# A change to a kernel

A Trainium2 kernel in raw Bass. Each change is traced through the code before it is run; then its result is given, and at the end why.

## The inputs

From the reference program:

~~~python
D_MODEL = 1024
BATCH = 1
SEQ = 512
DEPTH = 1
GRID_W = 64
CTX_LEN = 256
EPS = 1e-6
NA_HEADS = 8
HEAD_DIM = 64
NA_WIDTH = NA_HEADS * HEAD_DIM
NA_ROWS = 8
NA_COLS = 16
ROPE_THETA = 10000.0
SSD_HEADS = 8
SSD_HEAD_DIM = 64
SSD_WIDTH = SSD_HEADS * SSD_HEAD_DIM
SSD_GROUPS = 2
SSD_STATE = 128
SSD_CONV = 3
SSD_CHUNK = 128
GN = SSD_GROUPS * SSD_STATE
XBC_WIDTH = SSD_WIDTH + 2 * GN
MIX_WIDTH = NA_WIDTH + SSD_WIDTH
IN_WIDTH = 3 * NA_WIDTH + SSD_WIDTH + XBC_WIDTH + 2 * SSD_HEADS
D_FF = 2816
FFN_CONV = 3
N_MIXERS = 2
ATT_Q_HEADS = 16
ATT_KV_HEADS = 4
ATT_GROUP = ATT_Q_HEADS // ATT_KV_HEADS
ATT_HEAD_DIM = 64
WINDOW = 128
ATT_BLOCK = 128
REL_BUCKETS = 32
REL_MAX_DIST = 128
RET_HEADS = 4
RET_QK_DIM = D_MODEL // RET_HEADS
RET_V_DIM = 2 * RET_QK_DIM
RET_CHUNK = 128
ROPE_BASE = 10000.0
FFN_HIDDEN = -(-8 * D_MODEL // (3 * 256)) * 256
_drawn_inputs = setup_inputs
def setup_inputs(seed=0):
    out = dict(first_inputs(seed))
    for name, value in second_inputs(seed + 1).items():
        if name != "x":
            out[name + "_2"] = value
    return out
def setup_inputs(seed=0):
    import zlib
    import numpy as np
    out = dict(_drawn_inputs(seed))
    spreads = {}
    factors = {'ctx': 17.372,
     'rpb': 7.085,
     'ssd_conv_b': 8.0,
     'ssd_d': 8.0,
     'ffn_conv_b': 8.0,
     'att_sink_2': 8.0,
     'mix_norm_pre_2': 4.493,
     'mix_norm_post_2': 3.291,
     'ffn_norm_pre_2': 3.019,
     'ffn_norm_post_2': 4.415,
     'c_ctx': 5.075}
    for name, (base, spread) in spreads.items():
        noise = np.random.default_rng([zlib.crc32(name.encode()), seed]).standard_normal(out[name].shape)
        drawn = base * np.exp(spread * noise) if base else spread * noise
        out[name] = __import__('jax').numpy.asarray(drawn.astype(out[name].dtype))
    for name, factor in factors.items():
        out[name] = (out[name] * factor).astype(out[name].dtype)
    return out
~~~

## The kernel

This version passes the check below. Parts that the changes do not touch are left out, as marked.

~~~python
from contextlib import ExitStack
import concourse.bass as bass
import numpy as np
from concourse import mybir
ALU = mybir.AluOpType
ACT = mybir.ActivationFunctionType
F32 = mybir.dt.float32
F32R = mybir.dt.float32r
AX_X = mybir.AxisListType.X
P = 128
D = 1024
DC = D // P
S = 512
CTX = 256
ROWS = 8
EPS = 1e-6
# ... lines 17 to 26 left out
B_QKV, B_O, B_UP2, B_DOWN2, B_END = 49, 55, 59, 81, 92
KINDS = [("k", j) for j in range(4)] + [("v", j) for j in range(4)] + [("xs", j) for j in range(4)] \
    + [("b", 0), ("b", 1), ("c", 0), ("c", 1)] + [("z", j) for j in range(3)] + [("q", j) for j in range(4)] + [("z", 3)]
COLS = {"q": 0, "k": 512, "v": 1024, "z": 1536, "xs": 2048, "b": 2560, "c": 2816}
N_CTX = 14
DT_COL = 3072
KEY_COL = [0, 8, 24, 32]
VARIANT = [0, 1, 1, 2]
VAR_AT = [16, 8, 0]
WT = 48
PCOL, _at = {}, 0
for _n, _w in [("norm1", 8), ("norm2", 8), ("final", 8), ("mixpre", 8), ("mixpost", 8), ("ffnpre", 8),
               ("ffnpost", 8), ("ssdnorm", 4), ("conv", 32), ("d", 4), ("fconv", 4 * FC), ("adab", 48),
               ("adab2", 48), ("cvec", 16), ("c2", 8), ("sink", 16), ("dtb", 16), ("alog", 16), ("relb", 16)]:
    PCOL[_n] = (_at, _w)
# ... lines 42 to 48 stand in the diff
ARENA = 28672
A_HCTX, A_ACC1, A_VT, A_VCT, A_XSCT, A_BCT = 0, 2048, 6144, 8192, 9216, 10240
A_KT, A_KCT, A_X, A_XST, A_BT, A_CT, A_COS, A_SIN, A_TMP = 10752, 12800, 13824, 17920, 19968, 20992, 22016, 22528, 23040
A_QT, A_ZT, A_CON2, A_HCH = 13824, 25088, 17920, 13824
A_VCTX, A_VKEY, A_DTRAW, A_XTOK, A_BTOK, A_ROW1 = 0, 2048, 1024, 6144, 27136, 27136
A_PROB, A_PT = [9216, 9728, 10240, 1024], [23552, 22016]
A_HIN, A_XW, A_STATE, A_XDT, A_CS, A_CB, A_E = 2048, [23040, 24576], 1024, 0, 10240, 14336, 22016
A_XR, A_HID, A_ROW2, A_T, A_SQ = 0, 4096, 15360, 21504, 23552
A2_PT, A2_BIAS, A2_Q, A2_K, A2_PROB = 2048, 5120, 8192, 16384, 20480
A_PROW, A_TURN, A_XN, A_JUNK, A_XRT = 0, 2048, 16384, 20480, 24576
A_OVER = 8192
A_ASIDE = {57: 0, 58: 4096, 90: 8192, 91: 12288}
class Chain:
    def __init__(self, eng, sem):
        self.eng, self.sem, self.n, self.turn = eng, sem, 0, 0
# ... lines 64 to 72 left out
def build(nc, T):
    es = ExitStack()
    with es:
        def sb(name, shape, dt=F32):
            return es.enter_context(nc.sbuf_tensor(name, shape, dt))
        def sem(name):
            return es.enter_context(nc.semaphore(name))
        ps = [es.enter_context(nc.psum_tensor(f"bank{i}", [P, 512], F32)) for i in range(8)]
        w_raw = [sb(f"w_raw{s}", [P, BLK]) for s in range(2)]
        w_hi = [sb(f"w_hi{s}", [P, BLK], F32R) for s in range(2)]
        w_lo = [sb(f"w_lo{s}", [P, BLK], F32R) for s in range(2)]
        h_hi = sb("h_hi", [P, DC, S], F32R)
        h_lo = sb("h_lo", [P, DC, S], F32R)
        ada = sb("ada_ring", [P, 2 * BLK])
        par = sb("params", [P, NPAR])
        con = sb("constants", [P, NCON])
        wdt = sb("w_dt", [P, DC * 16])
# ... lines 90 to 96 stand in the diff
        over = sb("arena_rounded", [P, 16384], F32R)
        sb("arena_end", [P, ARENA - A_OVER - 16384])
        def view(tensor, at, *dims):
            v = tensor[:, at:at + int(np.prod(dims))]
            if len(dims) == 2:
                return v.rearrange("p (a b) -> p a b", b=dims[1])
            if len(dims) == 3:
                return v.rearrange("p (a b c) -> p a b c", b=dims[1], c=dims[2])
            return v
        def view4(tensor, at, a, b, c):
            return tensor[:, at:at + a * b * c].rearrange("p (a b c) -> p a b c", b=b, c=c)
        def A(at, *dims):
            return view(arena, at, *dims)
        def par_(name, rows=P):
            return par[0:rows, PCOL[name][0]:PCOL[name][0] + PCOL[name][1]]
        def con_(name):
            return con[:, CCOL[name][0]:CCOL[name][0] + CCOL[name][1]]
# ... lines 114 to 119 stand in the diff
        mod2 = view(small, 104, 48)
        silu_c2, gain3, gain4 = view(small, 152, DC), view(small, 160, DC), view(small, 168, DC)
        post1, post2 = view(small, 176, DC), view(small, 184, DC)
        neg_max, row_sum, row_inv, sink_e = (view(small, 192 + 16 * k, 16) for k in range(4))
        neg_a = small[:, 368:384]
        neg_sink, sink_in, ctx_top = view(small, 256, 16), view(small, 272, 16), view(small, 288, 16)
        dtok = view(small, 520, 6, 32)
        cscol = view(small, 712, 2, 48)
        tmp48 = view(small, 808, 2, 48)
        wend = view(small, 904, 2, 48)
        par_in, con_in, x_in, ctx_in, wdt_in, x_again, cs_in, con2_in = map(sem, (
            "par_in", "con_in", "x_in", "ctx_in", "wdt_in", "x_again", "cs_in", "con2_in"))
        raw_in = [sem(f"raw_in{s}") for s in range(2)]
        ada_in = [sem(f"ada_in{s}") for s in range(2)]
# ... lines 134 to 138 left out
        ctx_done, ctx_free = sem("ctx_done"), sem("ctx_free")
# ... lines 140 to 146 left out
        dt_done, dt_act, dt_dve = sem("dt_done"), sem("dt_act"), sem("dt_dve")
# ... lines 148 to 162 left out
                                              "ptr", "pt_act", "pt_dve", "pv", "ohi", "olo")}
        sd = {n: sem(f"ssd_{n}") for n in ("tr", "tok", "cs", "col", "wend", "xw", "st", "stf", "cb", "cbf", "bc",
                                           "diff", "dmin", "dexp", "e", "bcf", "m", "y", "yf", "yz", "sq", "mean", "root", "yn", "hi", "lo")}
        brow_dram = nc.dram_tensor("bias_rows", (16, 512), F32, kind="Internal").ap()
        copies_dram = nc.dram_tensor("bias_copies", (16, P, 512), F32, kind="Internal").ap()
        block = es.enter_context(nc.Block())
        row_slot = [ada[:, 0:BLK], ada[:, BLK:], A(A_ACC1, BLK), A(A_ACC1 + BLK, BLK)]
        X, XR, HC = A(A_X, DC, S), A(A_XR, DC, S), A(A_HCTX, DC, CTX)
        row1, row2 = A(A_ROW1, 1024), A(A_ROW2, 1024)
        HID = A(A_HID, FC, S)
        q1, kT, kcT, vcT = view4(arena, A_QT, 4, 2, S), A(A_KT, 4, S), A(A_KCT, 4, CTX), A(A_VCT, 4, CTX)
        xsT, xscT, bT, bcT, cT, zT = (A(A_XST, 4, S), A(A_XSCT, 4, CTX), A(A_BT, 2, S), A(A_BCT, 2, CTX),
                                      A(A_CT, 2, S), A(A_ZT, 4, S))
        vkey, vctx, xtok, btok = A(A_VKEY, 8, 512), A(A_VCTX, 2, 512), A(A_XTOK, 6, 512), A(A_BTOK, 6, 256)
# ... lines 177 to 183 stand in the diff
        aside = {b: (over[:, at:at + BLK], over[:, at + BLK:at + 2 * BLK]) for b, at in A_ASIDE.items()}
        def high_aside(act, b):
            act.wait_ge(raw_in[b % 2], 16 * (b // 2 + 1))
            nc.scalar.activation(aside[b][0], w_raw[b % 2][:], ACT.Copy).then_inc(hi_done, 1)
        def low_aside(pool, b):
            pool.wait_ge(hi_done, b + 1)
            for q in range(4):
                part = slice(q * 512, q * 512 + 512)
                last = nc.gpsimd.tensor_tensor(aside[b][1][:, part], w_raw[b % 2][:, part], aside[b][0][:, part], ALU.subtract)
            last.then_inc(lo_done, 1)
        def load_ada(eng, src, c, off=0):
            eng.wait_ge(ada_used, c - 1 + off)
            s = c % 2
            eng.dma_start(ada[:, s * BLK:(s + 1) * BLK], src).then_inc(ada_in[s], 16)
# ... lines 198 to 202 left out
        def high(act, b, off=0, used=None):
# ... lines 204 to 206 left out
            nc.scalar.activation(w_hi[b % 2][:], w_raw[b % 2][:], ACT.Copy).then_inc(hi_done, 1)
        def low(pool, b, off=0, used=None):
# ... lines 209 to 211 left out
            for q in range(4):
                part = slice(q * 512, q * 512 + 512)
                last = nc.gpsimd.tensor_tensor(w_lo[b % 2][:, part], w_raw[b % 2][:, part], w_hi[b % 2][:, part], ALU.subtract)
            last.then_inc(lo_done, 1)
        def chunk_products(b, ft, bank, k, first=0, final=DC - 1):
            hi, lo = (w[b % 2][:, :].rearrange("p (f k n) -> p f k n", f=2, k=DC) for w in (w_hi, w_lo))
            for m, (w, x) in enumerate(((hi, h_hi), (hi, h_lo), (lo, h_hi))):
# ... lines 219 to 241 left out
        def down_products(pe, b, off, gslot, bank_free=None):
            pe.wait_ge(lo_done, b + 1 + off)
            hi, lo = (w[b % 2][:, :].rearrange("p (k f n) -> p k f n", k=2, f=DC) for w in (w_hi, w_lo))
            def product(k, f):
                for m, (w, x) in enumerate(((hi, h_hi), (hi, h_lo), (lo, h_hi))):
# ... lines 247 to 263 left out
        def row_product(w, slot, k, t, h, start, stop):
            part, cols = slice(t * P, t * P + P), slice(512 * h, 512 * h + 512)
            for m, (x, n) in enumerate(((h_hi, 0), (h_lo, 0), (h_hi, 1))):
# ... lines 267 to 286 left out
        def squares(act, r, c, src, buf, n=S, scale=1.0):
# ... lines 288 to 291 left out
        def add_squares(dve, r, c, buf, n=S):
# ... lines 293 to 303 left out
        def mean(pe, r, buf, bank, n=S):
            pe.wait_ge(sq_used, 8 * r + 8)
            s = buf[:, 2, 0:n] if r != 1 else tmp[:, 3, 0:n]
            for t in range(n // P):
                last = nc.tensor.matmul(ps[bank][:, t:t + 1], s[:, t * P:(t + 1) * P], con_("mean")[:, 0:1], start=True, stop=True)
            last.then_inc(mean_done, 1)
        def mean_head(pe, r, buf, bank):
            pe.wait_ge(sq_used, 8 * r + 7)
            for t in range(4):
                nc.tensor.matmul(ps[bank][:, t:t + 1], buf[:, 2, t * P:(t + 1) * P], con_("mean")[:, 0:1], start=t == 0, stop=False)
        def mean_last(pe, r, buf, bank):
            pe.wait_ge(sq_done, 8 * r + 8)
            for t in range(4):
                last = nc.tensor.matmul(ps[bank][:, t:t + 1], buf[:, 1, t * P:(t + 1) * P], con_("mean")[:, 0:1], start=False, stop=t == 3)
# ... lines 318 to 320 left out
        def sqrt_table():
            nc.scalar.activation(warm, con_("eps"), ACT.Sqrt)
        def root(act, r, bank, n=S, eps="eps"):
            act.wait_ge(mean_done, r + 1)
            nc.scalar.activation(rcol[r], ps[bank][:, 0:n // P], ACT.Sqrt, bias=con_(eps)).then_inc(root_done, 1)
# ... lines 326 to 328 left out
        def spread(pe, r, bank, n=S, of=None):
            if of is None:
                pe.wait_ge(scale_done, r + 1)
            col = rcol[r] if of is None else of
            for t in range(n // P):
                last = nc.tensor.matmul(ps[bank][:, t * P:(t + 1) * P], col[:, t:t + 1].to_broadcast([P, P]), ident, start=True, stop=True)
            return last
        def affine(act, m, gain, shift, xn, hb, aside=None, turned=None):
            for c in range(DC):
# ... lines 338 to 340 left out
                if c == 0 and m in (1, 2):
                    nc.scalar.activation(h_hi[:, c, :], src, ACT.Identity, bias=shift(c), scale=gain(c)).then_inc(aff_done, 1)
                    continue
                nc.scalar.activation(h_hi[:, c, :], src, ACT.Identity, bias=shift(c), scale=gain(c))
# ... lines 345 to 350 left out
        def normalise(dve, link, m, src, xn, hb, bank, gain, shift, aside=None):
            for c in range(DC + 1):
# ... lines 353 to 360 left out
                if c >= 1:
                    dve.wait_ge(aff_done, 8 * m + c)
                    nc.vector.tensor_tensor(h_lo[:, c - 1, :], hb[:, (c - 1) % 2, :], h_hi[:, c - 1, :],
                                            ALU.subtract).then_inc(h_low, 1)
                if c == 4 and aside:
                    aside()
        SQ1, SQ2, SQF = A(A_TMP, 3, 512), A(A_SQ, 3, 512), view(ada, 0, 3, 512)
# ... lines 368 to 374 left out
        wdt_ready, hctx_scaled, xr_done, v2_done, v2_free, mod2_ready, wdt_h = map(sem, (
            "wdt_ready", "hctx_scaled", "xr_done", "v2_done", "v2_free", "mod2_ready", "wdt_h"))
# ... lines 377 to 400 left out
        def attention1_pe(pe, turns):
# ... lines 402 to 409 left out
            def turn(G, odd):
# ... lines 411 to 416 left out
                for kb in range(4):
                    part = slice(kb * 128, (kb + 1) * 128)
                    last = nc.tensor.transpose(ps[TURN1[u % 4]][:, part], prob1[u % 4][:, part], ident)
# ... lines 420 to 441 left out
        def out1(G, odd):
            j, t = G // 4, G % 4
            rows, at = slice(64 * odd, 64 * odd + 64), 128 * odd
            hi, lo = (h[rows, j:j + 1, :].rearrange("p a (r t c) -> p (a t) r c", r=ROWS, t=4)[:, t] for h in (h_hi, h_lo))
            return hi, lo, ps[7][rows, at:at + 128].rearrange("p (r c) -> p r c", r=ROWS)
        def attention1_act(act, turns):
# ... lines 448 to 455 left out
            def copy(G, odd):
# ... lines 457 to 462 left out
                nc.scalar.activation(pt1[G % 2][:, :, 128 * odd:128 * odd + 128],
                                     ps[TURN1[u % 4]][:, :].rearrange("p (k q) -> p k q", k=4), ACT.Copy).then_inc(s["pt"], 1)
            def out_high(G):
                act.wait_ge(s["pv"], G + 1)
                for odd in range(2):
                    hi, lo, src = out1(G, odd)
                    nc.scalar.activation(hi, src, ACT.Copy).then_inc(s["ohi"], 1)
# ... lines 470 to 479 left out
        def attention1_dve(dve, turns):
            s = at1
            def top(G, odd):
                j, t, u = G // 4, G % 4, 2 * G + odd
                local = ps[SCORE1[u % 3]][:, 0:256].rearrange("p (r c) -> p r c", r=ROWS)
                at, col = VAR_AT[VARIANT[t]], slice(u % 16, u % 16 + 1)
                dve.wait_ge(s["scores"], u + 1)
                nc.vector.tensor_tensor(local, local, mask[:, VARIANT[t]], ALU.add).then_inc(s["top"], 1)
                nc.vector.tensor_reduce(ctx_top[:, col], ps[SCORE1[u % 3]][:, 256:512], AX_X, ALU.min).then_inc(s["top"], 1)
                dve.wait_ge(s["top"], 2 * u + 2)
                nc.vector.tensor_tensor_reduce(out=local, in0=local, in1=bias_w[:, :, 2 * j + odd, at:at + 32], scale=-1.0,
                                               scalar=ctx_top[:, col], op0=ALU.add, op1=ALU.min,
                                               accum_out=neg_max[:, col]).then_inc(s["nmax"], 1)
# ... lines 493 to 496 left out
            def out_low(G):
                for odd in range(2):
                    dve.wait_ge(s["ohi"], 2 * G + odd + 1)
                    hi, lo, src = out1(G, odd)
                    nc.vector.tensor_tensor(lo, src, hi, ALU.subtract).then_inc(s["olo"], 1)
            for G in turns:
# ... lines 503 to 509 left out
                if G in (5, 7, 9, 11):
# ... lines 511 to 514 left out
                    last = nc.vector.tensor_tensor(w_lo[1][:, part], w_raw[1][:, part], w_hi[1][:, part], ALU.subtract)
# ... lines 516 to 524 left out
        q2, k2 = view(over, A2_Q - A_OVER, QH, 512), view4(over, A2_K - A_OVER, 4, 2, 512)
        b2 = view4(arena, A2_BIAS, 2, 4, 384)
        prob2, pt2 = A(A2_PROB, 8, 384), view4(arena, A2_PT, 2, 3, 512)
        vt2, vtok2 = view(ada, 0, 2, 512), view4(ada, 1024, 4, 4, 64)
# ... lines 529 to 538 left out
        def attention2_pe(pe, ahead):
# ... lines 540 to 549 left out
            def turn(G, hq):
# ... lines 551 to 556 left out
                for kb in range(hi - lo):
                    part = slice(kb * 128, (kb + 1) * 128)
                    last = nc.tensor.transpose(ps[hq][:, part], prob2[:, (4 * G + hq) % 8, part], ident)
# ... lines 560 to 603 left out
        def attention2_act(act, ahead):
# ... lines 605 to 614 left out
            def copy(G, hq):
# ... lines 616 to 621 left out
                nc.scalar.activation(pt2[:, G % 2, 0:n, place2(hq):place2(hq) + 128],
                                     ps[hq][:, 0:128 * n].rearrange("p (k q) -> p k q", k=n), ACT.Copy).then_inc(s["pt_act"], 1)
            def out_high(G):
                act.wait_ge(s["pv"], G + 1)
                nc.scalar.activation(out2(G, h_hi), ps[7][:, 0:256].rearrange("p (a n) -> p a n", a=2), ACT.Copy).then_inc(s["ohi"], 1)
# ... lines 627 to 661 left out
        def attention2_dve(dve, link, ahead):
# ... lines 663 to 684 left out
            def out_low(G):
                dve.wait_ge(s["ohi"], G + 1)
                nc.vector.tensor_tensor(out2(G, h_lo), ps[7][:, 0:256].rearrange("p (a n) -> p a n", a=2), out2(G, h_hi), ALU.subtract)\
# ... lines 688 to 730 left out
        def attention2_pool(pool):
            s = at2
            for G in range(NG):
# ... lines 734 to 740 left out
                if G in (8, 9, 10, 11):
# ... lines 742 to 744 left out
                    last = nc.gpsimd.tensor_tensor(w_lo[0][:, part], w_raw[0][:, part], w_hi[0][:, part], ALU.subtract)
# ... lines 746 to 749 left out
        decay = [view(ada, 1024 * u, 8, 128) for u in range(4)]
# ... lines 751 to 755 left out
        y_sq = ysq_buf[:, :].rearrange("p (f n) -> p f n", f=4)
        ORDER = [[4, 5, 0, 1, 2], [5, 4, 3, 2, 1]]
        AFTER = [[None, 0, 1, 2, 3], [None, 3, 2, 1, 0]]
        tri = [trif, trib]
# ... lines 760 to 791 left out
        def ssd_pe(pe):
# ... lines 793 to 801 left out
            def sums(c):
# ... lines 803 to 808 left out
                for d in range(2):
# ... lines 810 to 812 left out
                    for h in range(HEADS):
                        col = dtok[:, c, 16 + 8 * d + h:17 + 8 * d + h]
                        last = nc.tensor.matmul(ps[1 + 2 * d + h // 4][:, (h % 4) * 128:(h % 4 + 1) * 128],
                                                col.to_broadcast([P, P]), tri[d], start=True, stop=True)
# ... lines 817 to 836 left out
            def y_mean(c):
                pe.wait_ge(sd["sq"], c + 1)
                for f in range(4):
                    last = nc.tensor.matmul(ps[7][:, c:c + 1], y_sq[:, f, :], con_("mean512")[:, 0:1], start=f == 0, stop=f == 3)
                last.then_inc(sd["mean"], 1)
# ... lines 842 to 863 left out
        def y_spread(pe):
            pe.wait_ge(sd["root"], 2)
            for t in range(4):
                last = nc.tensor.matmul(ps[7][:, t * P:(t + 1) * P], y_root[:, t:t + 1].to_broadcast([P, P]), ident, start=True, stop=True)
            last.then_inc(sd["root"], 1)
        def ssd_act(act):
# ... lines 870 to 889 left out
            act.wait_ge(sd["mean"], 4)
            nc.scalar.activation(y_root, ps[7][:, 0:4], ACT.Sqrt, bias=con_("eps")).then_inc(sd["root"], 1)
            for hp in range(4):
                act.wait_ge(sd["yn"], hp + 1)
                nc.scalar.activation(h_hi[:, 4 + hp, :], xsT[:, hp, :], ACT.Copy).then_inc(sd["hi"], 1)
        def y_squares(act, c):
            act.wait_ge(sd["yz"], c + 1)
            if c:
                act.wait_ge(sd["mean"], c)
            nc.scalar.activation(y_sq, chunk_of(xsT, c), ACT.Square).then_inc(sd["sq"], 1)
        def ssd_dve(dve, link):
# ... lines 901 to 914 left out
            def exponents(n):
# ... lines 916 to 928 left out
                for half in range(2):
                    col = cscol[:, d, c * 8 + 4 * half:c * 8 + 4 * half + 4].unsqueeze(2).to_broadcast([P, 4, 128])
                    last = nc.vector.tensor_tensor(decay[n % 4][:, 4 * half:4 * half + 4, :],
                                                   ps[1 + 2 * d + half][:, :].rearrange("p (h i) -> p h i", h=4), col, ALU.subtract)
# ... lines 933 to 960 left out
            for hp in range(5):
# ... lines 962 to 964 left out
                if hp:
                    dve.wait_ge(sd["hi"], hp)
                    nc.vector.tensor_tensor(h_lo[:, 3 + hp, :], xsT[:, hp - 1, :], h_hi[:, 3 + hp, :], ALU.subtract)\
                        .then_inc(sd["lo"], 1)
        @block.sync
        def _(sp):
            sp.dma_start(par[:], T["par"]).then_inc(par_in, 16)
            for k in range(8):
# ... lines 973 to 975 left out
                if k == 1:
                    sp.dma_start(con[:], T["con"]).then_inc(con_in, 16)
                    sp.dma_start(wdt[:], T["wdt"]).then_inc(wdt_in, 16)
                if k == 3:
                    sp.dma_start(X, T["x"].rearrange("p (c n) -> p c n", c=DC)).then_inc(x_in, 16)
                if k == 5:
                    sp.dma_start(HC, T["ctx"].rearrange("p (c n) -> p c n", c=DC)).then_inc(ctx_in, 16)
# ... lines 983 to 986 left out
            sp.dma_start(arena[:, A_COS:A_COS + 1024], T["cs"]).then_inc(cs_in, 16)
            sp.wait_ge(h_low, 8)
            sp.dma_start(arena[0:32, A_CON2:A_CON2 + 1024], T["con2"]).then_inc(con2_in, 16)
# ... lines 990 to 1038 left out
                    load_block(sp, 59 + u, 2 * i)
            load_block(sp, 91)
            for t in range(4):
                sp.wait_ge(add_left, 4 + t + 1)
                sp.dma_start(T["out"][:, t, 0:512], XRT[:, t, 0:512]).then_inc(out_done, 16)
                sp.wait_ge(add_right, 4 + t + 1)
                sp.dma_start(T["out"][:, t, 512:D], XRT[:, t, 512:D]).then_inc(out_done, 16)
            sp.wait_ge(out_done, 16 * 8)
        @block.gpsimd
        def _(pool):
            def lows(b0, blocks):
                with pool.Fori(0, blocks // 2) as i:
                    low(pool, b0, 2 * i)
                    low(pool, b0 + 1, 2 * i)
            low(pool, 0)
# ... lines 1054 to 1060 stand in the diff
            attention1_pool(pool)
            ssd_pool()
            lows(B_OUT + 2, 32)
            def plain_sum(f):
                pool.wait_ge(sqf_done, f + 1)
                if f == 0:
                    nc.gpsimd.tensor_copy(SQF[:, 2, :], SQF[:, 0, :]).then_inc(sqf_used, 1)
                else:
                    pool.wait_ge(sqf_used, f)
                    nc.gpsimd.tensor_tensor(SQF[:, 2, :], SQF[:, 2, :], SQF[:, f % 2, :], ALU.add).then_inc(sqf_used, 1)
            low(pool, B_DOWN + 8)
            low(pool, B_DOWN + 9)
            for f in range(3):
                plain_sum(f)
            low(pool, B_DOWN + 10)
# ... lines 1076 to 1098 left out
        def _(pe):
            pe.wait_ge(silu_done, 1)
            for k in range(8):
# ... lines 1102 to 1105 left out
                if k == 5:
                    pe.wait_ge(con_in, 16)
                    mean(pe, 0, SQ1, 4)
                if k == 6:
                    spread(pe, 0, 4).then_inc(scale_out, 1)
            mean(pe, 1, SQ1, 5, CTX)
            pe.wait_ge(row_out, 1)
            rows = A(A_ACC1, 2048)
            for f in range(16):
                last = nc.tensor.transpose(ps[6][:, 2 * f:2 * f + 2], rows[0:2, f * 128:(f + 1) * 128], ident[0:2, 0:2])
            last.then_inc(modt_done, 1)
            spread(pe, 1, 5, CTX).then_inc(scale_out, 1)
            for k in range(DC):
                last = nc.tensor.matmul(ps[2 + k // 4][:, k % 4 * P:(k % 4 + 1) * P], silu_c[:, k, 0:1].to_broadcast([P, P]), ident,
                                        start=True, stop=True)
            last.then_inc(row1_done, 1)
            def ctx_product(n, off=0):
# ... lines 1123 to 1125 left out
                for k in range(DC):
                    if n == 0 and k % 2 == 0:
                        pe.wait_ge(hctx_low, k // 2 + 1)
                    for m, (w, x) in enumerate(((hi, hc_hi), (hi, hc_lo), (lo, hc_hi))):
                        last = nc.tensor.matmul(ps[4 + n % 2][:, 0:CTX], w[:, n % 2, k, :], x[:, k, :], start=k == 0 and m == 0, stop=k == DC - 1 and m == 2)
                last.then_inc(ctx_done, 1)
# ... lines 1132 to 1158 left out
            def turn_group(k):
                if k >= 2:
                    pe.wait_ge(tr_out, k - 1)
                if k == 0:
                    pe.wait_ge(tile_free, 8)
                    pe.wait_ge(brow_sb, 1)
                if k == 8:
                    pe.wait_ge(tap_silu, TAPS_OF_XS)
                if k == 12:
                    pe.wait_ge(dt_act, 1)
                if k == 16:
                    pe.wait_ge(tap_silu, TAPS_OF_BCT)
                for m, src in enumerate(TR[k][0]):
                    last = nc.tensor.transpose(ps[6 + k % 2][:, m * 128:(m + 1) * 128], src, ident)
                last.then_inc(tr_done, 1)
            def dt_products():
# ... lines 1175 to 1191 stand in the diff
                nc.tensor.matmul(ps[5][:, 0:48], trif, dtok[:, :, 16:24], start=True, stop=True)
                nc.tensor.matmul(ps[5][:, 48:96], trib, dtok[:, :, 24:32], start=True, stop=True)
                nc.tensor.matmul(ps[5][:, 96:192], ones, dtok[:, :, 16:32], start=True, stop=True).then_inc(sd["cs"], 1)
            for n in range(4, 22):
                w_in_tile(n, ctx=n < N_CTX)
                for k in TR_AFTER.get(n, ()):
                    turn_group(k)
                if n == 15:
                    dt_products()
                elif n == 16:
                    turn_dt()
                elif n == 18:
                    dt_sums()
            pe.wait_ge(tile_free, 20)
# ... lines 1206 to 1269 left out
            for k in range(DC):
                last = nc.tensor.matmul(ps[5 + k // 4][:, k % 4 * P:(k % 4 + 1) * P], silu_c2[:, k:k + 1].to_broadcast([P, P]), ident,
# ... lines 1272 to 1288 left out
            for t in range(4):
                last = nc.tensor.matmul(ps[4][:, 4 + t:5 + t], SQF[:, 2, t * P:(t + 1) * P], con_("mean")[:, 0:1], start=True, stop=True)
# ... lines 1291 to 1298 left out
            def turn_residual(f):
# ... lines 1300 to 1302 left out
                for t in range(4):
                    last = nc.tensor.transpose(ps[(4, 5, 7, 6)[f % 4]][:, t * P:(t + 1) * P], XR[:, f, t * P:(t + 1) * P], ident)
# ... lines 1305 to 1313 left out
            for j in range(4):
                pe.wait_ge(xrt_out, (5, 6, 8, 8)[j])
                for f in range(4):
                    at = 4 * (j % 2) + f
                    last = nc.tensor.matmul(ps[4 + j][:, f * P:(f + 1) * P], (post1, post2)[j // 2][:, at:at + 1].to_broadcast([P, P]), ident,
# ... lines 1319 to 1323 left out
            for t in range(4):
                for f in range(2):
                    at = (t % 2) * 256 + f * 128
                    last = nc.tensor.transpose(ps[4 + t // 2][:, at:at + 128], vt2[:, f, t * 128:(t + 1) * 128], ident)
# ... lines 1328 to 1352 left out
            def turn_normed(f, ts):
                for t in ts:
                    last = nc.tensor.transpose(ps[4 + f % 4][:, t * P:(t + 1) * P], XN[:, t, f * P:(f + 1) * P], ident)
# ... lines 1356 to 1419 left out
        def _(act):
# ... lines 1421 to 1427 left out
            for c in range(DC):
                squares(act, 1, c, HC[:, c, :], SQ1, CTX)
            act.wait_ge(con_in, 16)
            root(act, 0, 4)
            nc.scalar.activation(final_eps, par_("final"), ACT.Square).then_inc(root_final, 1)
            act.wait_ge(root_final, 1)
            nc.scalar.activation(final_eps, final_eps, ACT.Sqrt, bias=con_("eps")).then_inc(root_final, 1)
            high(act, 0)
            high(act, 1)
            act.wait_ge(ada_used, 8)
            for j in range(4):
                last = nc.scalar.activation(A(A_ACC1, 2048)[0:2, j * 512:(j + 1) * 512], ps[j][0:2, :], ACT.Copy)
            last.then_inc(row_out, 1)
            root(act, 1, 5, CTX)
# ... lines 1442 to 1448 stand in the diff
                act.wait_ge(hctx_high, 2 * c + 1)
                nc.scalar.activation(HC[:, c, :], HC[:, c, :], ACT.Identity, bias=mod1[:, c, 1:2],
                                     scale=gain1[:, c, 1:2]).then_inc(hctx_high, 1)
            taps = 0
            for n, (kind, j) in enumerate(KINDS):
                if n == 5:
                    load_ada(act, T["ada1"][10], 10)
                if 5 <= n < 15:
                    c = 2 * n + 1 if n < 9 else n + 9
                    load_ada(act, T["ada1"][c], c)
                if n == 8:
                    act.wait_ge(brow_out, 16)
                if kind in ("xs", "b", "c"):
                    m = {"xs": 0, "b": 4, "c": 6}[kind] + j
                    todo = [({"xs": xsT, "b": bT, "c": cT}[kind], ps[n % 4][:, :], tmp[:, 2, :], half_used, tile_free)]
                    if n < N_CTX:
                        todo.append(({"xs": xscT, "b": bcT}[kind], ps[4 + n % 2][:, 0:CTX], tmp[:, 3, 0:CTX], ctx_done, ctx_free))
                    for dst, src, buf, made, summed in todo:
                        act.wait_ge(made, n + 1)
                        if taps:
                            act.wait_ge(tap_silu, taps)
                        taps += 1
                        nc.scalar.activation(buf, src, ACT.Identity, bias=conv[:, 3, m:m + 1],
                                             scale=conv[:, 1, m:m + 1]).then_inc(tap_done, 1)
                        act.wait_ge(summed, n + 1)
                        nc.scalar.activation(dst[:, j, :], buf, ACT.Silu).then_inc(tap_silu, 1)
                if kind == "v":
                    act.wait_ge(half_used, n + 1)
                    act.wait_ge(tile_free, n)
                    for t in range(4):
                        last = nc.scalar.activation(v_win[t][:, j, :].rearrange("p (r c) -> p r c", r=ROWS),
                                                    tokens(ps[n % 4][:, :], KEY_COL[t], 32), ACT.Copy)
# ... lines 1481 to 1488 stand in the diff
                    nc.scalar.activation(dt_col[1], dt_col[1], ACT.Exp).then_inc(dt_act, 1)
                    act.wait_ge(dt_dve, 3)
                    nc.scalar.activation(dt_col[3], dt_col[2], ACT.Ln).then_inc(dt_act, 1)
                if n == 23:
                    attention1_act(act, range(1, 2))
                if kind == "z":
                    act.wait_ge(half_used, n + 1)
                    act.wait_ge(tile_free, n)
                    nc.scalar.activation(zT[:, j, :], ps[n % 4][:, :], ACT.Silu).then_inc(tile_free, 1)
                if kind == "q":
                    act.wait_ge(half_used, n + 1)
                    act.wait_ge(tile_free, n - 1)
                    act.wait_ge(tap_silu, taps)
                    for q in range(4):
                        to, of = slice(32 * q, 32 * q + 32), slice(32 * (q ^ 1), 32 * (q ^ 1) + 32)
                        last = nc.scalar.activation(tmp[to, 2 + j % 2, :], ps[n % 4][of, :], ACT.Copy)
                    last.then_inc(rot_done, 1)
                for k in TR_AFTER.get(n, ()):
# ... lines 1507 to 1509 left out
                    nc.scalar.activation(TR[k][1], ps[6 + k % 2][:, :], ACT.Copy).then_inc(tr_out, 1)
# ... lines 1511 to 1514 left out
                if kind == "q" and j == 1:
                    act.wait_ge(sd["col"], 1)
# ... lines 1517 to 1537 left out
            def glu(b0, f0, conv_taps, n):
# ... lines 1539 to 1542 left out
                for t in range(2):
                    act.wait_ge(low_chunks_read, n)
                    nc.scalar.activation(h_hi[:, 2 * t:2 * t + 2, :], HID[:, 2 * t:2 * t + 2, :], ACT.Copy).then_inc(g_hi, 1)
                gate(b0, f0, conv_taps, 21)
            def hidden_high(chunk, slot):
                nc.scalar.activation(h_hi[:, slot:slot + 2, :], HID[:, chunk, :], ACT.Copy).then_inc(g_hi, 1)
# ... lines 1549 to 1579 left out
            for k in range(2):
                act.wait_ge(row2_done, 1)
                nc.scalar.activation(row2[:, 512 * k:512 * k + 512], ps[5 + k][:, :], ACT.Copy).then_inc(row2_out, 1)
# ... lines 1583 to 1602 left out
            root(act, 3, 4, eps="epseps")
            high(act, B_QKV + 1)
            act.wait_ge(mod2_ready, 1)
            def residual_root():
                act.wait_ge(res_mean, 1)
                nc.scalar.activation(res_col, ps[4][:, 4:8], ACT.Sqrt, bias=con_("eps")).then_inc(res_root, 1)
            affine(act, 2, lambda c: gain3[:, c:c + 1], lambda c: mod2[:, c:c + 1], XN2, HB2, residual_root)
            def qk_highs(n):
                act.wait_ge(half_used, 2 * B_QKV + n + 1)
                if n < 2:
                    for k in range(4):
                        to, of = slice(64 * (k % 2), 64 * (k % 2) + 64), slice(64 * (k // 2), 64 * (k // 2) + 64)
                        last = nc.scalar.activation(k2[to, 2 * n + k // 2, 0, :], ps[n % 4][of, :], ACT.Copy)
                else:
                    for k in range(2):
                        last = nc.scalar.activation(q2[0:64, 2 * (n - 4) + k, :], ps[n % 4][64 * k:64 * k + 64, :], ACT.Copy, scale=0.125)
# ... lines 1619 to 1623 left out
            def residual_rows(f):
                act.wait_ge(xrt_ps, f + 1)
                nc.scalar.activation(XRT[:, :, f * P:(f + 1) * P], ps[(4, 5, 7, 6)[f % 4]][:, :].rearrange("p (t n) -> p t n", t=4), ACT.Copy)\
# ... lines 1627 to 1637 left out
            for j in range(4):
                act.wait_ge(prow_ps, j + 1)
                nc.scalar.activation(prow[j // 2][:, 512 * (j % 2):512 * (j % 2) + 512], ps[4 + j][:, :], ACT.Copy).then_inc(prow_out, 1)
# ... lines 1641 to 1654 left out
            def y_statistic(q, t):
                squared = junk if q < 4 else junk_end
                for h in range(2):
                    act.wait_ge(o_done, 2 * q + h + 1)
                    col = 2 * t + h
                    nc.scalar.activation(squared[:, h, :], ps[col][:, :], ACT.Square, accum_out=y_part[:, col:col + 1]).then_inc(o_sq, 1)
# ... lines 1661 to 1664 left out
            def x_statistic(t):
# ... lines 1666 to 1672 left out
                nc.scalar.activation(XN[:, t, 512:D], XRT[:, t, 512:D], ACT.Copy, scale=x_inverse[:, t:t + 1]).then_inc(xn_right, 1)
# ... lines 1674 to 1698 left out
        def _(dve):
# ... lines 1700 to 1726 left out
            for c in range(DC):
                add_squares(dve, 1, c, SQ1, CTX)
# ... lines 1729 to 1736 left out
            nc.vector.scalar_tensor_tensor(out=gain1, in0=mod1[:, 8:16, :], scalar=1.0,
                                           in1=par_("norm1").unsqueeze(2).to_broadcast([P, 8, 2]), op0=ALU.add,
                                           op1=ALU.mult).then_inc(mod_ready, 1)
            for c in range(DC):
                dve.wait_ge(aff_done, c + 1)
                nc.vector.tensor_tensor(h_lo[:, c, :], HB1[:, c % 2, :], h_hi[:, c, :], ALU.subtract).then_inc(h_low, 1)
                if c == 1:
                    dve.wait_ge(scale_out, 2)
                    nc.vector.tensor_tensor(HC, HC, ps[5][:, 0:CTX].unsqueeze(1).to_broadcast([P, DC, CTX]), ALU.mult).then_inc(hctx_scaled, 1)
                if c in (3, 5):
                    k = (c - 3) // 2
                    dve.wait_ge(row1_done, 1)
                    nc.vector.tensor_copy(row1[:, 512 * k:512 * k + 512], ps[2 + k][:, :]).then_inc(row1_out, 1)
            for c in range(0, DC, 2):
# ... lines 1751 to 1757 stand in the diff
                if turned is not None:
                    dve.wait_ge(rot_done, turned + 1)
                nc.vector.scalar_tensor_tensor(out=tmp[:, 0, :], in0=src[:, :], scalar=scale, in1=cosT, op0=ALU.mult, op1=ALU.mult)
                if turned is None:
                    for q in range(4):
                        to, of = slice(32 * q, 32 * q + 32), slice(32 * (q ^ 1), 32 * (q ^ 1) + 32)
                        last = nc.vector.scalar_tensor_tensor(out=tmp[to, 1, :], in0=src[of, :], scalar=scale, in1=sinT[to],
                                                              op0=ALU.mult, op1=ALU.mult)
                    link(last)
                    nc.vector.tensor_tensor(dst, tmp[:, 0, :], tmp[:, 1, :], ALU.add).then_inc(tile_free, 1)
                    return
                link(nc.vector.scalar_tensor_tensor(out=tmp[:, 1, :], in0=tmp[:, 2 + turned % 2, :], scalar=scale, in1=sinT,
                                                    op0=ALU.mult, op1=ALU.mult))
                for odd in range(2):
# ... lines 1772 to 1775 left out
            def dt_step(j):
                r = dt_col
                if j == 0:
# ... lines 1779 to 1782 left out
                    dve.wait_ge(dt_act, 3)
# ... lines 1784 to 1786 left out
                    nc.vector.tensor_tensor(r[1], r[1], r[3], ALU.subtract).then_inc(dt_dve, 1)
                elif j == 1:
                    dve.wait_ge(dt_dve, 3)
                    dve.wait_ge(dt_act, 4)
# ... lines 1791 to 1797 left out
                elif j == 2:
# ... lines 1799 to 1801 left out
                    for d in range(2):
                        last = nc.vector.tensor_tensor(tmp48[:, d, :].rearrange("p (c h) -> p c h", c=6), tot[:, d],
                                                       cscol[:, d, :].rearrange("p (c h) -> p c h", c=6), ALU.subtract)
                    last.then_inc(sd["col"], 1)
            taps = 0
            for n, (kind, j) in enumerate(KINDS):
# ... lines 1808 to 1810 left out
                bank, cbank = ps[n % 4], ps[4 + n % 2][:, 0:CTX]
                if n and kind != "v":
                    dve.wait_ge(tile_free, n)
                if n < N_CTX and kind in "kv":
                    dve.wait_ge(ctx_done, n + 1)
# ... lines 1816 to 1829 left out
                elif kind in ("xs", "b", "c"):
# ... lines 1831 to 1833 left out
                    outer_taps(tmp[:, 2, :], bank, conv, slice(m, m + 1), S, tile_free)
                    if n < N_CTX:
                        taps += 1
                        dve.wait_ge(tap_done, taps)
                        outer_taps(tmp[:, 3, 0:CTX], cbank, conv, slice(m, m + 1), CTX, ctx_free)
# ... lines 1839 to 1872 left out
            def hidden_low(n, chunk, slot):
                dve.wait_ge(g_hi, n)
                nc.vector.tensor_tensor(h_lo[:, slot:slot + 2, :], HID[:, chunk, :], h_hi[:, slot:slot + 2, :], ALU.subtract)\
                    .then_inc(g_split, 1)
            def gated(u, i=0):
                j, buf, bank = 2 * i + u, HB2[:, u % 2, :], 2 * (u % 2)
                dve.wait_ge(tap_done, 14 + u + 1 + 2 * i)
                outer_taps(buf, ps[bank], fconv, bass.ds(j, 1), S, tile_free)
# ... lines 1881 to 1934 left out
            for n in range(12):
# ... lines 1936 to 1939 left out
                if n < 2:
                    dve.wait_ge(qk_high, n + 1)
                    for k in range(4):
                        to, of = slice(64 * (k % 2), 64 * (k % 2) + 64), slice(64 * (k // 2), 64 * (k // 2) + 64)
                        last = nc.vector.tensor_tensor(k2[to, 2 * n + k // 2, 1, :], bank[of, :], k2[to, 2 * n + k // 2, 0, :], ALU.subtract)
                elif n < 4:
                    last = nc.vector.tensor_copy(vt2[:, n - 2, :], bank[:, :])
                else:
                    dve.wait_ge(qk_high, n - 1)
                    for k in range(2):
                        last = nc.vector.scalar_tensor_tensor(out=q2[64:128, 2 * (n - 4) + k, :], in0=bank[64 * k:64 * k + 64, :], scalar=0.125,
                                                              in1=q2[0:64, 2 * (n - 4) + k, :], op0=ALU.mult, op1=ALU.subtract)
# ... lines 1952 to 1958 left out
            def add_row(q, t, post):
                dve.wait_ge(o_sq, 2 * q + 1)
                nc.vector.tensor_scalar(y_mean[:, t:t + 1], y_part[:, 2 * t:2 * t + 1], 1.0 / D, EPS, ALU.mult, ALU.add).then_inc(o_bias, 1)
# ... lines 1962 to 1973 left out
            def right_square(t):
# ... lines 1975 to 1979 left out
                nc.vector.tensor_scalar(x_mean[:, t:t + 1], x_part[:, 2 * t + 1:2 * t + 2], 1.0 / D, EPS, ALU.mult, ALU.add).then_inc(x_bias, 1)
# ... lines 1981 to 1993 left out
            for c in range(DC):
                dve.wait_ge(aff_done, 24 + c + 1)
                nc.vector.tensor_tensor(h_lo[:, c, :], HB2[:, c % 2, :], h_hi[:, c, :], ALU.subtract).then_inc(h_low, 1)
# ... lines 1997 to 2013 left out
            hidden_low(22, slice(20, 22), 4)
            for t in range(4):
                add_row(4 + t, t, prow[1])
def t5_bucket(rel):
    nb = BUCKETS // 2
    exact = nb // 2
    n = np.abs(rel)
    nf = np.maximum(n, 1).astype(np.float32)
    ratio = np.log(nf / np.float32(exact)) / np.float32(np.log(MAX_DIST / exact))
    large = np.minimum(exact + (ratio * np.float32(nb - exact)).astype(np.int32), nb - 1)
    return np.where(rel > 0, nb, 0) + np.where(n < exact, n, large)
def constants():
    i = np.arange(P)
    f32 = np.float32
# ... lines 2028 to 2034 stand in the diff
        start = np.clip(qc - NA_COLS // 2, 0, 64 - NA_COLS)
        kc = KEY_COL[t] + np.arange(32)
        inside = (kc[None] >= start[:, None]) & (kc[None] < start[:, None] + NA_COLS)
        mask[:, VARIANT[t]] = np.where(np.tile(inside, (8, 1)), 0.0, NEG).astype(f32)[:, None, :]
    tok = np.arange(S)
    freqs = f32(10000.0) ** (-np.arange(16, dtype=f32) / f32(16))
    ang = np.concatenate([(tok // 64).astype(f32)[:, None] * freqs, (tok % 64).astype(f32)[:, None] * freqs], axis=1)
    cos, sin = np.cos(ang).T.astype(f32), np.sin(ang).T.astype(f32)
    cs = np.concatenate([np.tile(cos, (4, 1)), np.concatenate([-sin, sin, -sin, sin])], axis=1)
    rel = np.arange(512) - 255
    inside = np.abs(rel) <= WINDOW
    con2 = np.zeros((32, 1024), f32)
    con2[:, :512] = (t5_bucket(rel)[None] == np.arange(BUCKETS)[:, None]) & inside[None]
    con2[:, 512:] = np.where(inside, 0.0, NEG)[None]
    return con, mask.reshape(P, 768), cs, con2
def kernel(**inputs):
# ... lines 2051 to 2072 left out
    wdt = w_in[:, DT_COL:].reshape(DC, P, 16).transpose(1, 0, 2).reshape(P, DC * 16)
# ... lines 2074 to 2079 left out
    p = {
# ... lines 2081 to 2088 left out
        "cvec": np.stack([cols(a["c"][0]), cols(a["c_ctx"])], axis=2).reshape(P, 16), "c2": cols(a["c_2"][0]),
# ... lines 2090 to 2102 left out
    arrays = {
        "w": w, "wdt": wdt, "ada1": ada1, "ada2": ada2, "par": par, "rpb": rpb, "con": con, "mask": mask, "cs": cs, "con2": con2,
        "x": a["x"][0].T.reshape(DC, P, S).transpose(1, 0, 2).reshape(P, DC * S),
        "ctx": a["ctx"][0].T.reshape(DC, P, CTX).transpose(1, 0, 2).reshape(P, DC * CTX),
# ... lines 2107 to 2114 left out
    return np.ascontiguousarray(out.transpose(1, 0, 2).reshape(S, D))[None]
~~~

## The check

Each version is built for the chip and then run in the instruction-level simulator with its race detector on. The run must end, and the outputs must be finite and agree with the reference within bounds. A version can fail by a data race, a semaphore race, a deadlock, NaN or inf, wrong values, a read of memory that it has not written, or a refusal by the build. The simulator fills memory that was never written with NaN and refuses most reads of bytes that still belong to an earlier tile.

## Change 1, to the kernel above

~~~diff
--- before.py
+++ after.py
@@ -42,7 +42,7 @@
     _at += _w
 NPAR = _at
 CCOL, _at = {}, 0
-for _n, _w in [("ident", 128), ("trif", 128), ("trib", 128), ("ones", 128), ("mean", 128), ("mean512", 128), ("eps", 1), ("epseps", 1)]:
+for _n, _w in [("ident", 128), ("trif", 128), ("trib", 128), ("ones", 128), ("mean", 128), ("mean512", 128), ("eps", 1), ("epseps", 1), ("sumtwo", 16)]:
     CCOL[_n] = (_at, _w)
     _at += _w
 NCON = _at
@@ -90,7 +90,7 @@
         small = sb("small", [P, 1024])
         cdec = sb("chunk_decay", [P, 96])
         ysq_buf = sb("y_squares", [P, S])
-        wdt_hi, wdt_lo = sb("w_dt_hi", [P, DC * 16], F32R), sb("w_dt_lo", [P, DC * 16], F32R)
+        wdt_hl = sb("w_dt_parts", [P, DC * 32], F32R)
         with nc.sbuf_tensor("arena", [P, ARENA], F32) as arena:
             pass
         sb("arena_start", [P, A_OVER])
@@ -114,6 +114,7 @@
         ident, trif, trib, ones = con_("ident"), con_("trif"), con_("trib"), con_("ones")
         conv = par_("conv").rearrange("p (t n) -> p t n", t=4)
         fconv = par_("fconv").rearrange("p (t n) -> p t n", t=4)
+        wdt_parts = view(wdt_hl, 0, DC, 32)
         silu_c, mod1, gain1 = view(small, 0, DC, 2), view(small, 16, 16, 2), view(small, 48, DC, 2)
         modb = view(small, 64, 32)
         gain2 = view(small, 96, DC)
@@ -177,7 +178,7 @@
         cosT, sinT, tmp = A(A_COS, S), A(A_SIN, S), A(A_TMP, 4, 512)
         mask = ada[:, 3072:3840].rearrange("p (v r c) -> p v r c", v=3, r=8)
         bias_w = ada[:, 0:3072].rearrange("p (r h c) -> p r h c", h=NA_HEADS, r=8)
-        dtraw, dt_col = arena[0:16, A_DTRAW:A_DTRAW + S + CTX], [view(ysq_buf, 96 * k, 6, 16) for k in range(4)]
+        dtraw, dt_col = arena[0:32, A_DTRAW:A_DTRAW + S + CTX], [view(ysq_buf, 96 * k, 6, 16) for k in range(4)]
         onehot, negrow, brow = (arena[0:32, A_CON2:A_CON2 + 512], arena[0:16, A_CON2 + 512:A_CON2 + 1024],
                                 arena[0:16, A_CON2 + 1024:A_CON2 + 1536])
         hc_hi, hc_lo = view(over, A_HCH - A_OVER, DC, CTX), view(over, A_HCH - A_OVER + DC * CTX, DC, CTX)
@@ -1054,7 +1055,7 @@
             low(pool, 1)
             lows(2, 2)
             lows(4, 4)
-            pool.wait_ge(ctx_done, N_CTX)
+            pool.wait_ge(dt_done, 1)
             nc.gpsimd.memset(A(A_QT, 4096), 0.0).then_inc(at1["zero"], 1)
             lows(8, B_OUT - 8)
             low(pool, B_OUT)
@@ -1175,17 +1176,18 @@
                 pe.wait_ge(wdt_ready, 1)
                 pe.wait_ge(tr_out, 12)
                 for k in range(DC):
-                    col = slice(16 * k, 16 * k + 16)
-                    for m, (w, x) in enumerate(((wdt_hi, h_hi), (wdt_hi, h_lo), (wdt_lo, h_hi))):
-                        nc.tensor.matmul(ps[6][0:16, :], w[:, col], x[:, k, :], start=k == 0 and m == 0, stop=k == DC - 1 and m == 2)
+                    for m, x in enumerate((h_hi, h_lo)):
+                        nc.tensor.matmul(ps[6][0:32, :], wdt_parts[:, k, :], x[:, k, :], start=k == 0 and m == 0, stop=k == DC - 1 and m == 1)
                 for k in range(DC):
-                    last = nc.tensor.matmul(ps[7][0:16, 0:CTX], wdt[:, 16 * k:16 * k + 16], HC[:, k, :], start=k == 0, stop=k == DC - 1)
+                    for m, x in enumerate((hc_hi, hc_lo)):
+                        last = nc.tensor.matmul(ps[7][0:32, 0:CTX], wdt_parts[:, k, :], x[:, k, :], start=k == 0 and m == 0,
+                                                stop=k == DC - 1 and m == 1)
                 last.then_inc(dt_done, 1)
             def turn_dt():
                 pe.wait_ge(dt_act, 1)
                 pe.wait_ge(ctx_free, N_CTX)
                 for c in range(6):
-                    last = nc.tensor.transpose(ps[4][:, 16 * c:16 * c + 16], dtraw[:, c * 128:(c + 1) * 128], ident[0:16, 0:16])
+                    last = nc.tensor.matmul(ps[4][:, 16 * c:16 * c + 16], dtraw[:, c * 128:(c + 1) * 128], con_("sumtwo")[0:32, :], start=True, stop=True)
                 last.then_inc(sd["tr"], 1)
             def dt_sums():
                 pe.wait_ge(sd["tok"], 1)
@@ -1442,7 +1444,7 @@
             act.wait_ge(mod_ready, 1)
             affine(act, 0, lambda c: gain1[:, c, 0:1], lambda c: mod1[:, c, 0:1], None, HB1)
             act.wait_ge(wdt_in, 16)
-            nc.scalar.activation(wdt_hi[:], wdt[:], ACT.Copy).then_inc(wdt_h, 1)
+            nc.scalar.activation(wdt_parts[:, :, 0:16], wdt[:].rearrange("p (k n) -> p k n", k=DC), ACT.Copy).then_inc(wdt_h, 1)
             act.wait_ge(hctx_scaled, 1)
             for c in range(DC):
                 nc.scalar.activation(hc_hi[:, c, :], HC[:, c, :], ACT.Identity, bias=mod1[:, c, 1:2], scale=gain1[:, c, 1:2]).then_inc(hctx_high, 1)
@@ -1481,8 +1483,8 @@
                     last.then_inc(tile_free, 1)
                 if kind == "z" and j == 0:
                     act.wait_ge(dt_done, 1)
-                    nc.scalar.activation(dtraw[:, 0:S], ps[6][0:16, :], ACT.Copy)
-                    nc.scalar.activation(dtraw[:, S:], ps[7][0:16, 0:CTX], ACT.Copy).then_inc(dt_act, 1)
+                    nc.scalar.activation(dtraw[:, 0:S], ps[6][0:32, :], ACT.Copy)
+                    nc.scalar.activation(dtraw[:, S:], ps[7][0:32, 0:CTX], ACT.Copy).then_inc(dt_act, 1)
                 if kind == "z" and j == 1:
                     nc.scalar.activation(neg_a, par_("alog"), ACT.Exp).then_inc(dt_act, 1)
                     act.wait_ge(dt_dve, 1)
@@ -1751,7 +1753,7 @@
                 dve.wait_ge(hctx_high, 2 * c + 4)
                 nc.vector.tensor_tensor(hc_lo[:, c:c + 2, :], HC[:, c:c + 2, :], hc_hi[:, c:c + 2, :], ALU.subtract).then_inc(hctx_low, 1)
             dve.wait_ge(wdt_h, 1)
-            nc.vector.tensor_tensor(wdt_lo[:], wdt[:], wdt_hi[:], ALU.subtract).then_inc(wdt_ready, 1)
+            nc.vector.tensor_tensor(wdt_parts[:, :, 16:32], wdt[:].rearrange("p (k n) -> p k n", k=DC), wdt_parts[:, :, 0:16], ALU.subtract).then_inc(wdt_ready, 1)
             dve.wait_ge(con2_in, 16)
             dve.wait_ge(cs_in, 16)
             def rope(src, dst, scale, turned=None):
@@ -2028,7 +2030,8 @@
     trif = (i[:, None] <= i[None, :]).astype(f32)
     con = np.concatenate([np.eye(P, dtype=f32), trif, np.ascontiguousarray(trif.T), np.ones((P, P), f32),
                           np.full((P, P), 1.0 / D, f32), np.full((P, P), 1.0 / 512, f32),
-                          np.full((P, 1), EPS, f32), np.full((P, 1), EPS * EPS, f32)], axis=1)
+                          np.full((P, 1), EPS, f32), np.full((P, 1), EPS * EPS, f32),
+                          (i[:, None] % 16 == np.arange(16)[None, :]).astype(f32)], axis=1)
     mask = np.zeros((P, 3, 8, 32), f32)
     for t in range(4):
         qc = 16 * t + np.arange(16)
~~~

### Trace

1. The diff, hunk by hunk.
- `CCOL` gains `("sumtwo", 16)`, so `NCON` goes from 770 to 786.
- `wdt_hi` and `wdt_lo` (128 columns each) become one `wdt_hl`, 256 columns of F32R.
- `wdt_parts` is a [P, 8, 32] view of it.
- `dtraw` grows from 16 to 32 partitions over arena columns 1024 to 1791.
- Pool's wait before the zeroing of `A_QT` moves from `ctx_done` 14 to `dt_done` 1.
- `dt_products` writes 32 rows of `ps[6]` and `ps[7]`; the context half reads `hc_hi`/`hc_lo` instead of `HC`. `turn_dt` replaces six transposes by six matmuls with `sumtwo`.
- ACT writes the high half of `wdt_parts`.
- ACT copies 32 PSUM rows into `dtraw`.
- DVE writes the low half of `wdt_parts`.
- The constants gain a [128, 16] block.

2. Does `sumtwo` name the columns that the array fills? `CCOL` runs 6 × 128 = 768, then `eps` at 768, `epseps` at 769, `sumtwo` at 770 to 785. The concatenation appends its block last, after the two single columns, so the order matches. The DRAM tensor's declared shape is in lines left out. The load is `sp.dma_start(con[:], T["con"]).then_inc(con_in, 16)`, and PE executes `pe.wait_ge(con_in, 16)` at its `k == 5`, long before `turn_dt`. The bytes are there before the read.

3. Space, in bytes per partition. `w_raw`, `w_hi`, `w_lo`: 6 × 8192 = 49152. `h_hi`, `h_lo`: 32768. `ada`: 16384. `params`, with FC = 2816/128 = 22: 368 × 4 = 1472. Constants: 786 × 4 = 3144. `w_dt`: 512. `small`: 4096. `cdec`: 384. `ysq_buf`: 2048. `w_dt_parts`: 1024. Arena: 28672 × 4 = 114688. The total is 225672, against 229376 active bytes. The old total was 225608, so growth is 64 bytes, and 3704 remain. The SBUF page's 208 KiB after descriptor scratch was already exceeded by the passing version, so that reserve does not bind here.

4. Are the weight halves laid out properly and ordered? `wdt` has column 16k + n, and `"p (k n) -> p k n", k=DC` gives [P, 8, 16]. ACT writes `wdt_parts[:, :, 0:16]` and increments `wdt_h`. DVE runs `dve.wait_ge(wdt_h, 1)`, writes `[:, :, 16:32]` from `wdt` minus the high part, and increments `wdt_ready`. PE has `pe.wait_ge(wdt_ready, 1)`. For k = 0 the stationary is columns 0 to 31, for k = 4 columns 128 to 159, for k = 7 columns 224 to 255: all 256 are written. The outputs are F32R in SBUF, legal for both engines, and partitions come from dim 0 alone.

5. Is the sum still right? For m = 0, x is `h_hi`: rows 0 to 15 collect hi·hi, rows 16 to 31 lo·hi. For m = 1, `h_lo` adds hi·lo and lo·lo. The old form had three of those four terms, so the new one is no less exact. The start flag is set at k = 0, m = 0 only; the stop flag now falls at k = 7, m = 1, the last trip. The context loop has the same bounds. Each group has a whole bank to itself, 6 and 7, in quadrant 0, so neither clears the other's `has_written` bits. Both operands are F32R with 32 stationary columns and 512 or 256 moving ones, within one bank.

6. Is `hc_lo` complete when `dt_products` reads it? DVE increments `hctx_low` once per pair of chunks, four in all. `ctx_product` at n = 0 waits `k // 2 + 1` at even k, so at k = 6 it waits for 4. PE passes that before n = 15. The values equal the modulated `HC`, since ACT applies the same affine with `bias=mod1[:, c, 1:2]` to `HC` in place, and DVE subtracts `hc_hi` from it after `hctx_high` 2c + 4. Settled.

7. Who overwrites the `hc` bytes before n = 15? `hc_hi` covers 13824 to 15871 and `hc_lo` 15872 to 17919. `A_QT` = 13824 with 4096 columns is exactly that range, so the zeroing would destroy the new operands under the old wait, `ctx_done` 14. The new wait is on `dt_done`, which the last context matmul increments. The Trainium skill's TensorE page has matmuls complete in program order, so earlier reads are finished too. `A_CON2` and `A_XST` start at 17920, just past the end. `A_CB` (14336) belongs to SSD, behind this phase; the conv outputs and turned tiles use 17920 upwards or below 13824. `q1` itself receives its tiles at n = 19 and later, after `dt_products` on PE.

8. Could the later Pool wait close a cycle? `dt_products` follows tile n = 15. Tile n takes half of block n // 2, so n = 15 needs block 7. Pool has done `low(0)`, `low(1)`, `lows(2, 2)` (2, 3) and `lows(4, 4)` (4 to 7) before the wait, so `lo_done` reaches 8. Tile 16 needs block 8, which Pool produces after the memset, and PE issues it only after `dt_products`. PE's other waits there are `wdt_ready`, from DVE before its tile loop, and `tr_out` 12, from ACT's copies up to its n = 15. `turn_group(12)` waits `dt_act` 1, which ACT gives at n = 16 after `dt_done`. The group schedule `TR_AFTER` is left out, but its waits are unaltered. No printed line on the way to `dt_done` needs the zeroing or block 8. The path drains.

9. Do rows 16 to 31 of `dtraw` meet other data? Columns 1024 to 1791 lie in `HC` (0 to 2047). ACT writes them after `dt_done`; DVE's reads of `HC` finished before `hctx_low` 4, which PE saw before its increment. PE no longer reads `HC` there at all. `vctx` is 0 to 1023 and `vkey` starts at 2048, so the free range is as before. Later users, such as `prob1[3]` and `A_STATE`, overlay the same columns on all partitions; the read by `turn_dt` ends in `sd["tr"]` as formerly. Clear of collision.

10. Is `turn_dt` legal and right? Stationary is `dtraw[:, c*128:(c+1)*128]`, [32, 128] fp32; moving is `sumtwo[0:32]`, [32, 16] fp32; output [128, 16]. Entry (t, n) is the sum over rows with k % 16 == n, that is rows n and n + 16: high plus low. c = 0 writes columns 0 to 15, c = 3 columns 48 to 63, c = 5 columns 80 to 95, as the transposes did. Each start flag clears the bank's bits, not its data, and nothing accumulates after it. `ps[4]` is freed by `pe.wait_ge(ctx_free, N_CTX)`, and `dt_act` 1 covers both copies, as ScalarE is strict FIFO and the increment sits on the second.

11. Weighing. No fault was found. The riskiest new access is PE's read of `hc_hi`/`hc_lo` against Pool's zeroing of the same bytes, closed by `pool.wait_ge(dt_done, 1)`. The remaining doubt is in left-out lines: the declaration of `T["con"]` and any other use of the removed weight names. The forecast is a pass.

Verdict before the run: it passes the check (chance of passing: 90 in 100).

### Result

The version passed the check. It also gave the right result on a Trainium2 chip.

## Why change 1 passed

A near version failed with a data race:

~~~text
RaceCondition: Single-core race (core 0)
READ(arena_rounded) without proper synchronization with prior op WRITE(arena) which is Pool instruction #38, but this READ is only synchronized with Pool instructions through #37.
Prior Instruction I-357 :  PL Memset wait:S[ctx_done]>=14 out=[dt.float32@arena_set+13824:[[28672, 128], [1, 4096]]] mode=Const constant=0  update:S[att1_zero]++1
Current Instruction I-1746 :  PE Matmult out=[dt.float32@bank7_set:[[512, 32], [1, 256]]] in=[dt.float32r@arena_rounded_set+5632:[[16384, 128], [1, 256]], dt.float32r@w_dt_parts_set:[[256, 128], [1, 32]]] start_tensor_calc=True stop_tensor_calc=False tile_size=(128, 32) tile_position=(0, 0) 
~~~

From that version to this one:

~~~diff
--- before.py
+++ after.py
@@ -1056,5 +1056,5 @@
             lows(2, 2)
             lows(4, 4)
-            pool.wait_ge(ctx_done, N_CTX)
+            pool.wait_ge(dt_done, 1)
             nc.gpsimd.memset(A(A_QT, 4096), 0.0).then_inc(at1["zero"], 1)
             lows(8, B_OUT - 8)
~~~

The change moves the context half of `dt_products` from `HC` to `hc_hi`/`hc_lo`. `A_HCH` is 13824 and `hc_hi` and `hc_lo` are 2048 columns each, so they fill 13824 to 17919. That is exactly the range of `nc.gpsimd.memset(A(A_QT, 4096), 0.0)`. Before the change these products read `HC` at columns 0 to 2047, so waiting for `ctx_done` 14 was enough.

`pool.wait_ge(dt_done, 1)` now protects the range: `last.then_inc(dt_done, 1)` sits on the last context product. The TensorE page says matmuls complete in program order, so every earlier read is finished too.

The near version differs only in that wait. Its message names the pair: memset I-357 under `S[ctx_done]>=14`, writing from 13824, and Matmult I-1746 reading `arena_rounded_set+5632`. 8192 + 5632 = 13824, with `bank7_set`, weights at offset 0 and `start_tensor_calc=True`: the first context product, k = 0, m = 0. `ctx_done` 14 comes from tile 13, while `dt_products` follows tile 15, so nothing orders the zeroing against that read. That zeros would reach the dt sums is likely; not run.

The later wait closes no cycle: `lows(4, 4)` has already made block 7, enough for tile 15, and block 8 is first needed by tile 16.

The trace in hindsight. The forecast was right. Step 7 decided it: it named the overlap of `A_QT` with `hc_hi`/`hc_lo`, the danger of the old `ctx_done` 14, and the wait that closes it; the near version's message confirms that pair.

Step 5 is false in "The old form had three of those four terms": that holds only for the token half. The old context half was one product per k, `wdt` by `HC`, eight in all; it is now sixteen products of rounded parts. The comparison passing settles the accuracy.

Step 3's sum recounts to 225672, with 3704 left. Step 8 leaned on the left-out `TR_AFTER` and tile-to-block lines; the run ending settles it. The `T["con"]` shape and stray uses of old weight names are settled by the build.

To carry over. When an operand is switched to another buffer, list every write that reuses the new buffer's bytes and check that its wait covers the new last reader, not merely the old one.
